# A change to a kernel

A Trainium2 kernel in Tile. Each change is traced through the code before it is run; then its result is given, and at the end why.

## The inputs

From the reference program:

~~~python
D_MODEL = 1024
BATCH = 1
SEQ = 256
DEPTH = 2
GRID_W = 64
CTX_LEN = 256
A_WIDTH = 512
A_GROUPS = 4
A_GROUP_DIM = A_WIDTH // A_GROUPS
A_CHUNK = 128
B_HEADS = 4
B_HEAD_DIM = 64
B_QK = B_HEADS * 2 * B_HEAD_DIM
B_V = B_HEADS * 2 * B_HEAD_DIM
Q_BLOCK = 128
ROPE_BASE = 10000.0
C_HEADS = 4
C_HEAD_DIM = 128
C_WIDTH = C_HEADS * C_HEAD_DIM
C_CONV = 3
GDN_CHUNK = 64
N_BRANCHES = 3
D_FF = 2816
FFN_CONV = 3
EPS = 1e-6
IN_SPLITS = (A_WIDTH, A_WIDTH, B_QK, B_QK, B_V, C_WIDTH, C_WIDTH, C_WIDTH, C_WIDTH,
             2 * C_HEADS, 2 * C_HEADS, N_BRANCHES * D_MODEL)
D_IN = sum(IN_SPLITS)
kernel_name = 'hybrid_gated_branch_diffusion_block'
~~~

The reference program's inputs, by name, type and shape:

~~~text
x: float32 [1, 256, 1024]
c: float32 [1, 1024]
ctx: float32 [1, 256, 1024]
c_ctx: float32 [1024]
w_mod: float32 [2, 1024, 6144]
b_mod: float32 [2, 6144]
norm1_g: float32 [2, 1024]
w_in: float32 [2, 1024, 7696]
sgu_norm_g: float32 [2, 4, 128]
sgu_w: float32 [2, 4, 128, 128]
sgu_b: float32 [2, 4, 128]
w_a_br: float32 [2, 512, 1024]
q_norm_g: float32 [2, 64]
k_norm_g: float32 [2, 64]
lambda_q1: float32 [2, 64]
lambda_k1: float32 [2, 64]
lambda_q2: float32 [2, 64]
lambda_k2: float32 [2, 64]
subln_g: float32 [2, 128]
w_b_br: float32 [2, 512, 1024]
conv_qkv_w: float32 [2, 3, 1536]
a_log: float32 [2, 2, 4]
dt_bias: float32 [2, 2, 4]
gdn_norm_g: float32 [2, 128]
w_c_br: float32 [2, 512, 1024]
w_o: float32 [2, 1024, 1024]
norm2_g: float32 [2, 1024]
w_up: float32 [2, 1024, 5632]
conv_ffn_w: float32 [2, 3, 5632]
w_down: float32 [2, 2816, 1024]
~~~

## The kernel

This version passes the check below. Parts that the changes do not touch are left out, as marked.

~~~python
import itertools
import math
from contextlib import ExitStack
import numpy as np
import concourse.bass as bass
import concourse.tile as tile
from concourse import mybir
F32 = mybir.dt.float32
F32R = mybir.dt.float32r
BF16 = mybir.dt.bfloat16
I32 = mybir.dt.int32
AF = mybir.ActivationFunctionType
# ... lines 13 to 15 left out
L = 2
D = 1024
NT = 512
SEQ = 256
DFF = 2816
# ... lines 21 to 27 stand in the diff
               ("alog", 8), ("dtb", 8), ("qg", 64), ("kg", 64)):
    PO[_n] = (_o, _o + _w)
    _o += _w
NP = _o
NPP = PO["cq"][0]
# ... lines 33 to 41 left out
def shape_constants():
    c = np.zeros((128, NCST), np.float32)
    def put(name, a):
        s, e = CO[name]
        c[:, s:e] = np.asarray(a, np.float32).reshape(128, e - s)
    p = np.arange(128)
    half, r = p // 64, p % 64
    put("ident", np.eye(128))
    put("ones", np.ones((128, 2)))
# ... lines 51 to 54 left out
    f = np.arange(64)
    triS, mE, mA, isf = (np.zeros((128, 2, n)) for n in (64, 64, 64, 4))
    for y in range(2):
        fwd = half == y
        put(f"tri{y}", same & np.where(fwd[:, None], low, up))
        if y == 0:
            put("sbo", same * np.where(fwd, -1.0, 1.0)[:, None])
        triS[:, y] = np.where(fwd[:, None], r[:, None] <= f, r[:, None] >= f)
        mE[:, y] = np.where(np.where(fwd[:, None], f >= r[:, None], f <= r[:, None]), 0.0, NEG)
        mA[:, y] = np.where(f < r[:, None], 0.0, NEG if y == 0 else -NEG)
# ... lines 65 to 70 left out
    put("eye4", np.tile(np.eye(32), (4, 1)))
    put("eye2", np.tile(np.eye(16), (8, 1)))
    nf = 16
    inv = (np.float32(10000.0) ** (-np.arange(nf, dtype=np.float32) / np.float32(nf))).astype(np.float32)
    t = np.arange(SEQ)
    row = (t // 64).astype(np.float32)[:, None] * inv
    col = (t % 64).astype(np.float32)[:, None] * inv
    cs, sn = np.zeros((SEQ, 2, 2, nf), np.float32), np.zeros((SEQ, 2, 2, nf), np.float32)
    for i, a in enumerate((row, col)):
        cs[:, i, 0] = cs[:, i, 1] = np.cos(a)
        sn[:, i, 0], sn[:, i, 1] = -np.sin(a), np.sin(a)
    put("cos", cs.reshape(2, 128, 64).transpose(1, 0, 2))
    put("sin", sn.reshape(2, 128, 64).transpose(1, 0, 2))
    return c
def host_layout(i):
    i = {k: np.asarray(v) for k, v in i.items()}
    f = np.ascontiguousarray
    o = {}
    both = np.concatenate([i["ctx"][0], i["x"][0]], 0)
# ... lines 90 to 96 stand in the diff
        return a.reshape(l, k // 128, 128, m // 128, 128).transpose(0, 3, 2, 1, 4)
    o["wfm"] = f(fm(np.concatenate([w[:, :, 3072:3584], w[:, :, 2560:3072], w[:, :, 3584:4608], w[:, :, 0:512],
                                    w[:, :, 4624:7696]], 2)))
    tm = np.concatenate([w[:, :, 1536:2048], w[:, :, 2048:2560], w[:, :, 1024:1536], w[:, :, 512:1024]], 2)
    o["wtm"] = f(tm.reshape(L, 2, 4, 128, 8, 256).transpose(0, 4, 1, 3, 2, 5))
    o["wba"] = f(w[:, :, 4608:4624].reshape(L, 8, 128, 16).transpose(0, 2, 1, 3))
    br = np.stack([i["w_a_br"], i["w_b_br"], i["w_c_br"]], 1)
    o["wbr"] = f(br.reshape(L, 3, 4, 128, 4, 2, 128).transpose(0, 1, 4, 3, 5, 2, 6))
    o["wo"] = f(fm(i["w_o"]))
    o["wup"] = f(fm(i["w_up"]))
    o["wdn"] = f(i["w_down"].reshape(L, 2, 11, 128, 8, 128).transpose(0, 1, 4, 3, 2, 5))
    o["sguw"] = f(i["sgu_w"].transpose(0, 3, 1, 2))
    o["sgub"] = f(np.broadcast_to(i["sgu_b"].reshape(L, 1, 512), (L, 128, 512)))
    pr = np.zeros((L, 128, NP), np.float32)
# ... lines 111 to 113 left out
    def cols(a):
        return a.reshape(L, -1, 128).transpose(0, 2, 1)
    def rep(a):
        return np.broadcast_to(a.reshape(L, 1, -1), (L, 128, a.reshape(L, -1).shape[1]))
    put("bmod", cols(i["b_mod"]))
    put("n1g", cols(i["norm1_g"]))
    put("n2g", cols(i["norm2_g"]))
    cq = i["conv_qkv_w"]
    put("cq", cols(np.concatenate([cq[:, :, 512:1024], cq[:, :, 0:512], cq[:, :, 1024:]], 2)))
# ... lines 123 to 126 left out
    for name, key in (("alog", "a_log"), ("dtb", "dt_bias")):
        a = i[key]
        sw = a[:, ::-1]
        put(name, np.concatenate([np.broadcast_to(a.reshape(L, 1, 8), (L, 64, 8)),
                                  np.broadcast_to(sw.reshape(L, 1, 8), (L, 64, 8))], 1))
    put("qg", rep(i["q_norm_g"]))
    put("kg", rep(i["k_norm_g"]))
    o["lam"] = f(rep(np.stack([i["lambda_q1"], i["lambda_k1"], i["lambda_q2"], i["lambda_k2"]], 1)))
# ... lines 135 to 137 left out
def steps(it, *counts):
    for n in counts:
        for _ in range(n):
            next(it, None)
        yield
# ... lines 143 to 147 left out
class _Kernel:
    def __init__(self, tc, a, out, es, dbg):
# ... lines 150 to 152 left out
        self.cp = pool("cp", 1)
        self.wp = pool("wp", 2)
        self.hp = pool("hp", 1)
        self.sp = pool("sp", 1)
        self.tp = pool("tp", 3)
# ... lines 158 to 162 left out
    def slot(self, i, name, shape, dt=F32):
        return self.sp.tile(shape, dt, tag=f"S{i}", name=name)
    def tmp(self, name, shape, dt=F32, tag="t2", bufs=None):
        return self.tp.tile(shape, dt, tag=tag, name=name, **({} if bufs is None else {"bufs": bufs}))
    def small(self, name, shape, tag=None, bufs=1):
        return self.cp.tile(shape, F32, tag=tag or name, name=name, bufs=bufs)
    BANKS = {"p": 2, "g": 3, "a": 2, "b": 1}
    def bank(self, tag, name):
        return self.ps.tile([128, 512], F32, tag=tag, name=name, bufs=self.BANKS[tag])
# ... lines 172 to 174 left out
    def P(self, l, name, j=None, n=1):
        s, e = PO[name]
        par = self.part[:, l, :] if e <= NPP else self.par[l]
        off = 0 if e <= NPP else NPP
        if j is None:
            return par[:, s - off:e - off]
        return par[:, s - off + j:s - off + j + n]
    def tt(self, out, a, b, op):
        self.nc.vector.tensor_tensor(out=out, in0=a, in1=b, op=op)
    def mul(self, out, a, b):
        self.tt(out, a, b, ALU.mult)
    def add(self, out, a, b):
        self.tt(out, a, b, ALU.add)
# ... lines 188 to 191 left out
    def stt(self, out, a, s, b, op0, op1):
        self.nc.vector.scalar_tensor_tensor(out=out, in0=a, scalar=s, in1=b, op0=op0, op1=op1)
    def act(self, out, a, f, scale=1.0, bias=0.0, **k):
        self.nc.scalar.activation(out, a, f, bias=bias, scale=scale, **k)
    def mm(self, out, lhsT, rhs, start=True, stop=True, **k):
        self.nc.tensor.matmul(out, lhsT, rhs, start=start, stop=stop, **k)
    def rsqrt(self, out, src, scale, bias, chain):
        nc = self.nc
        shape = list(out.shape)
        v, t = (self.cp.tile(shape, F32, tag="rsq" + n + chain, name="rsq" + n, bufs=1) for n in "vt")
        if bias is None:
            v = src
        elif isinstance(bias, float):
            self.ts(v, src, scale, bias, ALU.mult, ALU.add)
        else:
            self.stt(v, src, scale, bias, ALU.mult, ALU.add)
        self.ts(out.bitcast(I32), v.bitcast(I32), -0.5, float(0x5F3759DF), ALU.mult, ALU.add)
        self.mul(t, out, out)
        self.mul(t, t, v)
        self.stt(t, t, -10 / 3, t, ALU.add, ALU.mult)
        self.stt(out, t, 5.0, out, ALU.add, ALU.mult)
        self.mul(t, out, out)
        self.stt(t, t, -0.5 * 0.375 ** 3, v, ALU.mult, ALU.mult)
        self.stt(out, t, 1.5 * 0.375, out, ALU.add, ALU.mult)
    def split(self, hi, lo, src):
        self.act(hi, src, AF.Copy)
        self.sub(lo, src, hi.bitcast(F32))
    def wload(self, src, n):
        r = self.wp.tile([128, n], F32, tag="wr", name="wr", bufs=3)
        self.nc.sync.dma_start(out=r, in_=src)
        return r
    def wblock(self, src, n, step):
        hi, lo = [], []
        r = self.wload(src, n)
        for s in range(0, n, step):
            m = min(step, n - s)
            h = self.wp.tile([128, m], F32R, tag="wh", name="wh", bufs=4)
            o = self.wp.tile([128, m], F32R, tag="wl", name="wl", bufs=4)
# ... lines 230 to 233 left out
    def mm3(self, ps, wh, wl, xh, xl, first, last):
        self.mm(ps, wh, xh, start=first, stop=False)
        self.mm(ps, wl, xh, start=False, stop=False)
        self.mm(ps, wh, xl, start=False, stop=last)
    def proj_fm(self, src, kt, xh, xl, c0, ps):
        wh, wl = self.wblock(src, kt * 128, 512)
# ... lines 240 to 242 left out
    def first_load(self, srcs, i, j):
        r = self.wp.tile([128, 2, 512], F32, tag="wr", name="wr2", bufs=3)
# ... lines 245 to 247 left out
    def first_w(self, srcs, i, js):
        w = []
        for j in js:
            if j % 2 == 0:
                if (i, j) not in self.ahead:
                    self.first_load(srcs, i, j)
                r = self.ahead.pop((i, j))
            h, o = (self.wp.tile([128, 512], F32R, tag=t, name=t, bufs=4) for t in ("wh", "wl"))
# ... lines 256 to 258 left out
    def proj_first(self, srcs, xh, xl, c0, pss):
        n = NT - c0
        for i in range(2):
            for j0 in range(0, len(srcs), 4):
                js = range(j0, min(j0 + 4, len(srcs)))
                if i == 0 and j0 == 0:
                    next(self.rest, None)
                w = self.first_w(srcs, i, js)
                parts = ([0, 1], [2, 3]) if i == 0 and j0 == 0 else ([0, 1, 2, 3],)
                for ks in parts:
                    if i + j0 + ks[0] > 0:
                        next(self.rest, None)
                    order = [(k, j) for k in ks for j in js]
                    if i == 1:
                        order.sort(key=lambda t: t[1])
                    for k, j in order:
# ... lines 275 to 278 left out
    def run(self):
        nc = self.nc
        self.ahead, self.late, self.alt = {}, [], 0
        xf, N = self.start()
        xsrc = self.a["xT"]
        for l in range(L):
# ... lines 285 to 297 stand in the diff
                    nc.scalar.dma_start(out=xsrc[:, 4 * j:4 * j + 4], in_=xf.t[j])
        for m0, m1 in ((0, 4), (4, 6), (6, 7), (7, 8)):
            nc.sync.dma_start(out=self.out[:, m0:m1], in_=xf.t[m0 // 4][:, m0 % 4:(m1 - 1) % 4 + 1, 256:512])
    def load_par(self, l, eng=None):
        self.par[l] = self.cp.tile([128, NP - NPP], F32, tag="par", name="par")
        (eng or self.nc.scalar).dma_start(out=self.par[l], in_=self.a["par"][:, l, NPP:])
    def start(self):
        nc = self.nc
        cT = self.cp.tile([128, 8, 2], F32, tag="cT", name="cT")
        nc.sync.dma_start(out=cT, in_=self.a["cT"])
        self.cst0 = self.cp.tile([128, NFIRST], F32, tag="cst0", name="cst0")
        nc.sync.dma_start(out=self.cst0, in_=self.a["cst"][:, :NFIRST])
        self.part = self.cp.tile([128, L, NPP], F32, tag="part", name="part")
        nc.sync.dma_start(out=self.part, in_=self.a["par"][:, :, :NPP])
        xf = self.load_x(self.a["xT"], nc.sync, 2)
        self.par = {}
        self.sc = self.cp.tile([128, 8, 32], F32, tag="scond", name="scond")
        nc.vector.memset(self.sc, 0.0)
        self.act(self.sc[:, :, 0:2], cT, AF.Silu)
        self.modv = [self.small(f"modv{l}", [128, 48, 2]) for l in range(L)]
        self.nlam = {}
        self.wm = {}
        order = [(g, h) for gs in ((2, 0), (3, 1)) for h in range(2) for g in gs]
# ... lines 321 to 327 stand in the diff
        self.first = steps(mods, 0, 1)
        mods = steps(mods, 1, 2, 2, 2)
        N = self.norm_begin(0, 0, xf, 0, mods=mods)
        for k in range(8):
            self.norm_add(N, k)
        return xf, N
    def load_rest(self):
        nc = self.nc
        self.load_par(0, nc.sync)
        self.cst = self.cp.tile([128, NKEEP - NFIRST], F32, tag="cst", name="cst")
        nc.sync.dma_start(out=self.cst, in_=self.a["cst"][:, NFIRST:NKEEP])
        mk = self.tmp("mk", [128, 256])
        nc.sync.dma_start(out=mk, in_=self.a["cst"][:, NKEEP:])
        self.identb = self.cp.tile([128, 128], BF16, tag="identb", name="identb")
        nc.vector.tensor_copy(self.identb, self.C("ident"))
        self.maskb = self.cp.tile([128, 2, 128], BF16, tag="maskb", name="maskb")
        nc.vector.tensor_copy(self.maskb.rearrange("p a b -> p (a b)"), mk)
    def load_x(self, src, eng=None, step=4):
        t = [self.slot(4 + j, f"xf{j}", [128, 4, NT]) for j in range(2)]
        for j in range(2):
            for i in range(0, 4, step):
                (eng or self.nc.scalar).dma_start(out=t[j][:, i:i + step], in_=src[:, 4 * j + i:4 * j + i + step])
        return _Two(t)
    def lam(self, l):
        nc = self.nc
        lt = self.tmp("lamt", [128, 256])
        nc.scalar.dma_start(out=lt, in_=self.a["lam"][l])
        v = lt.rearrange("p (a b d) -> p a b d", a=2, b=2)
        pr = self.tmp("lamp", [128, 2, 64])
        s = self.small("lams", [128, 2])
        self.mul(pr, v[:, :, 0], v[:, :, 1])
        nc.vector.tensor_reduce(out=s, in_=pr, axis=AX.X, op=ALU.add)
        self.act(s, s, AF.Exp)
        li = 0.8 - 0.6 * math.exp(-0.3 * l)
# ... lines 362 to 386 stand in the diff
        mv = m4.rearrange("p (j b r) -> p b j r", b=4, r=32)
        pc = self.bank("b", "pmc")
        for b in range(4):
# ... lines 390 to 407 stand in the diff
            self.mod_product(pm[:, :256], self.wm.pop((g, h)))
            self.mod_finish(0, pm[:, :256], 4 * g + 2 * h, 2)
            yield
    def norm_begin(self, l, n, xf, c0, slots=(), mods=None):
        N = dict(l=l, n=n, xf=xf, c0=c0, mods=mods, s=24 * n)
        N["xn"] = _Two([self.slot(i, "xn", [128, 4, NT]) for i in slots]) if slots else xf
        N["a1"] = self.small(f"a1_{l}{n}", [128, 8, 2])
        N["hh"] = self.hp.tile([128, 8, NT], F32R, tag="hh", name="hh")
# ... lines 416 to 426 stand in the diff
    def norm_add(self, N, k):
        x, c0 = N["xf"], N["c0"]
        if k == 0:
            self.act(N["sum"], x[:, k, c0:], AF.Square)
        else:
            sq = self.tmp("sq", [128, NT - c0])
            self.act(sq, x[:, k, c0:], AF.Square)
            self.add(N["sum"], N["sum"], sq)
        if N["mods"] is None:
            for v, cs in self.halves(c0):
                self.nc.vector.tensor_scalar_mul(N["xn"][:, k, cs], x[:, k, cs], N["a1"][:, k, v:v + 1])
    def norm_end(self, N, fill=iter(())):
        c0, mods, hh, hl, xn, a1, s = (N[i] for i in ("c0", "mods", "hh", "hl", "xn", "a1", "s"))
        mv = self.modv[N["l"]]
        nt = (NT - c0) // 128
        halves = self.halves(c0)
        next(fill, None)
        pss = self.bank("b", "pss")
        for t in range(nt):
            self.mm(pss[:, t:t + 1], N["sum"][:, t * 128:t * 128 + 128], self.C("ones")[:, 0:1])
        rs = self.small("rs", [128, 4], bufs=2)
        self.rsqrt(rs[:, :nt], pss[:, :nt], 1.0 / D, EPS, "n")
        next(fill, None)
        pb = self.bank("a", "pb")
        for t in range(nt):
            self.mm(pb[:, 128 * t:128 * t + 128], rs[:, t:t + 1].to_broadcast([128, 128]), self.C("ident"))
        for k in range(8):
            if mods is None:
                self.mul(xn[:, k, c0:], xn[:, k, c0:], pb[:, :NT - c0])
                for v, cs in halves:
                    sh = mv[:, s + k, v:v + 1]
                    self.act(hh[:, k, cs], xn[:, k, cs], AF.Identity, bias=sh)
                    self.stt(hl[:, k, cs], xn[:, k, cs], sh, hh[:, k, cs].bitcast(F32), ALU.add, ALU.subtract)
        def rest():
            for k0 in range(0, 8, 2):
                if k0 < 4:
                    for k in (k0, k0 + 1):
                        self.mul(xn[:, k, c0:], xn[:, k, c0:], pb[:, :NT - c0])
                next(mods)
                self.norm_gain(N, k0, k0 + 2)
                for k in (k0, k0 + 1):
                    for v, cs in halves:
                        sc, sh = a1[:, k, v:v + 1], mv[:, s + k, v:v + 1]
                        if k0 < 4:
                            self.act(hh[:, k, cs], xn[:, k, cs], AF.Identity, scale=sc, bias=sh)
                            self.ts(xn[:, k, cs], xn[:, k, cs], sc, sh, ALU.mult, ALU.add)
                        else:
                            self.stt(xn[:, k, cs], xn[:, k, cs], sc, pb[:, cs], ALU.mult, ALU.mult)
                            self.act(hh[:, k, cs], xn[:, k, cs], AF.Identity, bias=sh)
                            self.stt(hl[:, k, cs], xn[:, k, cs], sh, hh[:, k, cs].bitcast(F32), ALU.add, ALU.subtract)
                    if k0 < 4:
                        self.sub(hl[:, k, c0:], xn[:, k, c0:], hh[:, k, c0:].bitcast(F32))
                yield
# ... lines 480 to 486 stand in the diff
        self.gdn_beta(g)
        with self.tc.high_priority(offset=AHEAD):
# ... lines 489 to 496 stand in the diff
        with self.tc.high_priority(offset=AHEAD):
            o = self.gdn_scan(g, U)
        if l == 0:
            self.lam(l)
        ya = self.sgu()
        z = self.gdn_z()
        if l > 0:
            self.lam(l)
        yb = self.attn_core()
        yacc = self.branch(0, self.parts(ya, "ya", 4, 5), None, False)
        with self.tc.high_priority(offset=AHEAD):
            yc = self.gdn_out(o, z)
        yacc = self.branch(2, self.parts(yc, "yc", 4, 5), yacc, False)
        yh, yl = self.branch(1, self.parts(yb, "yb", 7, 8), yacc, True)
        xf = self.load_x(xsrc)
        N = self.norm_begin(l, 1, xf, c0, (6, 7))
# ... lines 513 to 520 stand in the diff
    def resid(self, l, s, m, xf, p, c0, scale):
# ... lines 522 to 528 stand in the diff
            ps = slice(256 * v - c0, 256 * v - c0 + 256)
            self.stt(xf[:, m, cs], p[:, ps], gt[:, m, v:v + 1], xf[:, m, cs], ALU.mult, ALU.add)
    def parts(self, y, name, s0, s1):
        h = self.slot(s0, name + "h", [128, 4, NT], F32R)
        lo = self.slot(s1, name + "l", [128, 4, NT], F32R)
# ... lines 534 to 536 left out
    def branch(self, i, y, acc, final):
        l, c0 = self.l, self.c0
        yh, yl = y
        n = NT - c0
        if acc is None:
            acc = [self.slot((6, 1)[j], f"yacc{j}", [128, 4, NT]) for j in range(2)]
        if final:
            oh = [self.slot((9, 3)[j], f"yoh{j}", [128, 4, NT], F32R) for j in range(2)]
            ol = [self.slot((2, 10)[j], f"yol{j}", [128, 4, NT], F32R) for j in range(2)]
        wb = None
# ... lines 547 to 552 stand in the diff
                wb = self.wblock(self.a["wbr"][l, i, m // 2], 1024, 512)
            pb = self.bank("p", "pbr")
            for k in range(4):
                s = slice(k * 128, k * 128 + 128)
                self.mm3(pb[:, :n], wb[0][m % 2][:, s], wb[1][m % 2][:, s], yh[:, k, c0:], yl[:, k, c0:], k == 0, k == 3)
            dst = acc[m // 4][:, m % 4, c0:]
            if i == 0:
                self.stt(dst, sg, 1.0, pb[:, :n], ALU.add, ALU.mult)
            else:
                t = self.tmp("bt", [128, n])
                self.stt(t, sg, 1.0, pb[:, :n], ALU.add, ALU.mult)
                self.add(dst, dst, t)
            if final:
                self.split(oh[m // 4][:, m % 4, c0:], ol[m // 4][:, m % 4, c0:], dst)
        return (oh, ol) if final else acc
    def sgu(self):
        nc, l, c0 = self.nc, self.l, self.c0
        gu = self.slot(10, "gu", [128, 4, NT])
# ... lines 571 to 576 stand in the diff
        nc.scalar.dma_start(out=wT, in_=self.a["sguw"][l])
        nc.scalar.dma_start(out=bs, in_=self.a["sgub"][l].rearrange("p (g i) -> p g i", g=4))
        def use(gr, t0, p):
            gv = self.tmp("gv", [128, 2, 2, 128])
            self.act(gv, p.rearrange("p (t g c) -> p t g c", t=2, g=2), AF.Gelu_apprx_tanh)
            sq = self.tmp("gsq", [128, 2, 2, 128])
            self.act(sq, gv, AF.Square)
            ss = self.small("gss", [128, 2, 2], bufs=2)
            nc.vector.tensor_reduce(out=ss, in_=sq, axis=AX.X, op=ALU.add)
            self.rsqrt(ss, ss, 1.0 / 128, EPS, "s")
            self.mul(gv, gv, ss.unsqueeze(3).to_broadcast([128, 2, 2, 128]))
            self.late.append(lambda: mix(gr, t0, gv))
        def mix(gr, t0, gv):
            pm = self.bank("g", "pmix")
            pv = pm.rearrange("p (g t i) -> p g t i", g=2, t=2)
            for t in range(2):
                for g in range(2):
                    self.mm(pv[:, g, t], gv[:, t, g, :], wT[:, 2 * gr + g, :])
            for g in range(2):
                G = 2 * gr + g
                mx = self.tmp("mx", [128, 2, 128])
                self.stt(mx, pv[:, g], self.P(l, "sg", G), bs[:, G].unsqueeze(1).to_broadcast([128, 2, 128]),
                         ALU.mult, ALU.add)
# ... lines 600 to 605 left out
    def proj_tm(self, g, c0, use, ahead=False):
        pairs = range(c0 // 256, 2)
        pt = {i: self.bank("p", f"ptm{i}") for i in pairs}
        for kb in range(2):
            wh, wl = self.wblock(self.a["wtm"][self.l, g, kb].rearrange("p k m -> p (k m)"), 1024, 512)
            for i in pairs:
                for tt in range(2):
                    o = pt[i][:, 256 * tt:256 * tt + 256]
                    xs = slice((2 * i + tt) * 128, (2 * i + tt) * 128 + 128)
                    for kk in range(4):
# ... lines 616 to 618 left out
                        self.mm(o, self.hh[:, k, xs], wh[j][:, ws], start=f, stop=False, skip_group_check=True)
                        self.mm(o, self.hl[:, k, xs], wh[j][:, ws], start=False, stop=False, skip_group_check=True)
                        self.mm(o, self.hh[:, k, xs], wl[j][:, ws], start=False, stop=k == 7, skip_group_check=True)
# ... lines 622 to 627 left out
    def flush(self):
        while self.late:
            self.late.pop(0)()
    def attn_project(self):
        nc, l, c0 = self.nc, self.l, self.c0
        tabs = {}
        for nm in ("q", "k"):
            g = self.P(l, nm + "g")
            ct = self.small(f"ct{nm}", [128, 2, 64])
            st = self.small(f"st{nm}", [128, 2, 64])
            self.mul(ct, self.C("cos").rearrange("p (t d) -> p t d", t=2), g.unsqueeze(1).to_broadcast([128, 2, 64]))
# ... lines 639 to 643 left out
        qT = self.slot(7, "qhT", [128, 4, NT])
        kT = self.slot(8, "akT", [128, 4, NT])
        vB = self.slot(9, "vB", [128, 4, 512])
        self.aq, self.ak, self.av = qT, kT, vB
        self.qscale = self.small("qscale", [128, 4, 8])
        def use_qk(nm, dstT, gr):
            g, ct, st = tabs[nm]
            def use(t0, p):
                p8 = self.tmp("axq", [128, 2, 4, 64], tag="ta", bufs=3)
                self.act(p8, p.rearrange("p (t h d) -> p t h d", t=2, d=64), AF.Copy)
                sq = self.tmp("asq", [128, 2, 4, 64], tag="ta", bufs=3)
                self.act(sq, p8, AF.Square)
                ss = self.small("qkss", [128, 2, 4], bufs=2)
                nc.vector.tensor_reduce(out=ss, in_=sq, axis=AX.X, op=ALU.add)
                rs = self.small("qkrs", [128, 2, 4], bufs=2)
                self.rsqrt(rs, ss, 1.0 / 64, EPS, "q")
                xc = self.tmp("axc", [128, 2, 4, 64], tag="ta", bufs=3)
                if t0 == 0:
                    self.mul(xc, p8, g.unsqueeze(1).unsqueeze(1).to_broadcast([128, 2, 4, 64]))
                else:
                    xs = sq
                    self.mul(xc, p8, ct.unsqueeze(2).to_broadcast([128, 2, 4, 64]))
# ... lines 666 to 668 left out
                    for t in range(2):
                        for b in range(2):
                            self.mul(x5[:, t, :, :, b, :], p5[:, t, :, :, 1 - b, :],
                                     s5[:, t, :, b, :].unsqueeze(1).to_broadcast([128, 4, 2, 16]))
                    self.add(xc, xc, xs)
                if nm == "k":
                    self.mul(xc, xc, rs.unsqueeze(3).to_broadcast([128, 2, 4, 64]))
# ... lines 676 to 686 left out
        def one(w):
            gr = w % 2
            if w < 2:
                self.proj_tm(w, 0, use_qk("k", kT, gr), l == 0)
            elif w < 4:
                self.proj_tm(w, 0, lambda t0, p, gr=gr: self.act(
                    vB[:, t0:t0 + 2, 256 * gr:256 * gr + 256], p.rearrange("p (t c) -> p t c", t=2), AF.Copy))
# ... lines 694 to 699 stand in the diff
        yb = self.slot(2, "yb", [128, 4, NT])
        gain = self.small("subg", [128, 1], bufs=2)
        li = 0.8 - 0.6 * math.exp(-0.3 * l)
        nc.vector.tensor_scalar_mul(gain, self.P(l, "sub"), 1.0 - li)
        for t in range(c0 // 128, 4):
            nk = 256 if t < 2 else 512
            nq = nk // 128
            s0 = self.small("s0", [128, 4], bufs=2)
            ss = self.small("oss", [128, 4], bufs=2)
            on = self.tmp("on", [128, 4, 128], tag="ta", bufs=3)
            for h in range(4):
                pr = self.tp.tile([128, 2, 512], F32, tag="p4", name="pr", bufs=2)
                mx = self.small("mx2", [128, 2], bufs=3)
                sm = self.small("sm2", [128, 2], bufs=3)
                qs = self.qscale[:, t, 2 * h:2 * h + 2]
                pss = []
                for m in range(2):
                    p = self.bank("a", "psc")
                    self.mm(p[:, :nk], self.aq[64 * m:64 * m + 64, h, 128 * t:128 * t + 128],
# ... lines 719 to 721 left out
                self.stt(mx, mx, -1.0, qs, ALU.mult, ALU.mult)
                for m in range(2):
                    self.act(pr[:, m, :nk], pss[m][:, :nk], AF.Exp, scale=qs[:, m:m + 1], bias=mx[:, m:m + 1],
                             accum_out=sm[:, m:m + 1])
                w = self.small("w1", [128, 1], bufs=3)
                nc.vector.reciprocal(w, sm[:, 1:2])
                self.stt(w, w, sm[:, 0:1], self.nlam[l], ALU.mult, ALU.mult)
                nc.vector.tensor_copy(s0[:, h:h + 1], sm[:, 0:1])
                at = pr[:, 1, :nk]
                self.stt(at, pr[:, 1, :nk], w, pr[:, 0, :nk], ALU.mult, ALU.add)
                pT = self.bank("g", "paT")
                for j in range(nq):
                    nc.tensor.transpose(pT[:, 128 * j:128 * j + 128], at[:, 128 * j:128 * j + 128], self.C("ident"))
                aT = self.tmp("aT", [128, nk], tag="ta", bufs=3)
                self.act(aT, pT[:, :nk], AF.Copy)
                po = self.bank("g", "po")
                for j in range(nq):
                    self.mm(po[:, :128], aT[:, 128 * j:128 * j + 128],
                            self.av[:, j, 128 * h:128 * h + 128], start=j == 0, stop=j == nq - 1)
                self.act(on[:, h], po[:, :128], AF.Copy)
                self.act(aT[:, :128], on[:, h], AF.Square, accum_out=ss[:, h:h + 1])
# ... lines 743 to 745 left out
            self.mul(on, on, ss.unsqueeze(2).to_broadcast([128, 4, 128]))
# ... lines 747 to 749 left out
            self.act(yb[:, :, 128 * t:128 * t + 128], pT.rearrange("p (h t) -> p h t", h=4), AF.Copy,
                     scale=gain)
# ... lines 752 to 758 left out
    def to_tiles(self, dst, src, c0, f):
        d = dst[:, c0:].rearrange("p (s c t) -> p s c t", c=4, t=64)
        v = src.rearrange("p (s c t) -> p s c t", c=4, t=64)
        self.act(d[:, :, 0:2], v[:, :, 0:4:3], f)
        self.act(d[:, :, 2:4], v[:, :, 1:3], f)
    def conv3(self, p, l, name, j, nt, dst, c0):
        w = [self.P(l, name, i * nt + j) for i in range(3)]
        n = NT - c0
        self.act(dst, p[:, :n], AF.Copy, scale=w[1])
        d = dst.rearrange("p (s t) -> p s t", t=SEQ)
        q = p[:, :n].rearrange("p (s t) -> p s t", t=SEQ)
        self.stt(d[:, :, 1:], q[:, :, :SEQ - 1], w[0], d[:, :, 1:], ALU.mult, ALU.add)
        self.stt(d[:, :, :SEQ - 1], q[:, :, 1:], w[2], d[:, :, :SEQ - 1], ALU.mult, ALU.add)
    def gdn_conv(self, j, dst, cc, ssp, p=None):
        l = self.l
        if p is None:
            self.alt += 1
            p = self.bank(("pp", "pa")[l][self.alt % 2], "pqkv")
            self.proj_fm(self.a["wfm"][l, j], 8, self.hh, self.hl, cc, p)
            self.flush()
        t = self.tmp("cv", [128, NT - cc])
        self.conv3(p, l, "cq", j, 12, t, cc)
        d = dst[:, j % 4, :]
        self.to_tiles(d, t, cc, AF.Silu)
        if ssp is not None:
            sq = self.tmp("csq", [128, NT])
            self.act(sq[:, cc:], d[:, cc:], AF.Square)
            if self.late:
                self.late.pop(0)()
            self.late.append(lambda: sums(sq))
# ... lines 789 to 818 left out
        g.update(kT=kT, pq=pk[4:])
        return g
    def gdn_qv(self, g):
        l, c0 = self.l, self.c0
# ... lines 823 to 832 left out
        g.update(qT=qT, vT=vT)
# ... lines 834 to 853 left out
        nc, l, c0 = self.nc, self.l, self.c0
# ... lines 855 to 859 left out
        g.update(ktok=ktok, A=A, inT=inT)
# ... lines 861 to 889 left out
        self.mm(pe, self.identb, self.mask(w), start=False, stop=True)
# ... lines 891 to 894 left out
        nc, c0 = self.nc, self.c0
        vtok = self.slot(5, "vtok", [128, 4, 4, 128])
        qT, kT, inT = g["qT"], g["kT"], g["inT"]
        g.update(vtok=vtok)
# ... lines 899 to 912 left out
    def gdn_gates(self, pbt, rk, vk):
        nc, l = self.nc, self.l
        sm = lambda n: self.small("g_" + n, [128, 4, 8])
        src = pbt[:, 0:64].rearrange("p (t b d h) -> p t b d h", t=4, b=2, d=2)
# ... lines 917 to 928 left out
        self.act(e, e, AF.Exp, scale=-1.0)
# ... lines 930 to 981 left out
    def gdn_scan(self, g, U):
        nc, l, c0 = self.nc, self.l, self.c0
        S = self.tp.tile([128, 2, 4, 128], F32, tag="gS", name="gS", bufs=1)
        res = []
        for s in range(2):
            out_s = c0 == 0 or s == 1
            o = {}
            for step in range(4):
                y = step // 2
                P = step if y == 0 else 3 - step
# ... lines 992 to 994 left out
            for P in range(2):
# ... lines 996 to 999 left out
                sc = self.small("gosc", [128, 4], bufs=2)
# ... lines 1001 to 1009 left out
    def gdn_solve(self, g):
        nc, l, A = self.nc, self.l, g["A"]
        X = self.tp.tile([128, 32, 32], F32, tag="t4a", name="sX", bufs=1)
# ... lines 1013 to 1017 left out
        Lm = self.tp.tile([128, 32, 32], F32, tag="t4b", name="sL", bufs=1)
        T = self.tp.tile([128, 1024], F32, tag="t4c", name="sT", bufs=1)
# ... lines 1020 to 1028 left out
        LC = self.tp.tile([128, 32, 32], F32, tag="t4a", name="sLC", bufs=1)
        nc.vector.transpose(LC.rearrange("p i t -> p (i t)"), Lf)
        Lt = self.tp.tile([128, 32, 32], F32, tag="t4c", name="sLt", bufs=1)
        self.act(Lt, Lm.rearrange("p i c -> p c i"), AF.Copy)
        LR = self.tp.tile([128, 32, 32], F32, tag="t4b", name="sLR", bufs=1)
        nc.vector.transpose(LR.rearrange("p i t -> p (i t)"), Lt.rearrange("p c i -> p (c i)"))
        Z = self.tp.tile([128, 32, 32], F32, tag="t4c", name="sZ", bufs=1)
# ... lines 1036 to 1050 left out
        for a in range(2):
            for y in range(2):
                src = LCv if a == y else LRv
# ... lines 1054 to 1059 left out
        for hb in range(2):
            pu = self.bank("g", "pU2")
            for i in range(16):
                th = hb * 16 + i
                y = (th // 4) % 2
                for a in range(2):
# ... lines 1066 to 1068 left out
                    if a == y:
                        self.mm(o, LR[r, :, th], Z[r, th], tile_position=(64 * a, ro))
                    else:
                        self.mm(o, Z[r, th], LR[r, :, th], tile_position=(64 * a, ro))
# ... lines 1073 to 1078 left out
        for t in range(4):
            Ut = U[:, t].rearrange("p y h i -> p (y h) i")
            self.mul(Ut, Ut, g["r1"][:, t].unsqueeze(2).to_broadcast([128, 8, 64]))
        return U
    def gdn_step(self, q, U, S, t, y, first, out_s, o, P):
# ... lines 1084 to 1088 left out
        b128 = lambda n: q[n][:, t, hs].unsqueeze(2).to_broadcast([128, 4, 128])
        rhs = vtok[:, t]
        if not first:
            pk = self.bank("g", "pkS")
            for h in range(4):
                for a in range(2):
                    self.mm(pk[R[a], 128 * h:128 * h + 128], q["kT"][:, h, 128 * t + 64 * a:128 * t + 64 * a + 64], S[:, dirs[a], h, :])
            rhs = self.tmp("rhs", [128, 4, 128], tag="tg", bufs=4)
            for h in range(4):
                self.stt(rhs[:, h], pk[:, 128 * h:128 * h + 128], q["neG"][:, t, 4 * y + h:4 * y + h + 1], vtok[:, t, h],
                         ALU.mult, ALU.add)
        V = self.bank("g", "pV")
        for h in range(4):
            for a in range(2):
                self.mm(V[R[a], 128 * h:128 * h + 128], U[R[a], t, y, h, :], rhs[R[a], h, :])
        V4 = V.rearrange("p (h e) -> p h e", h=4)
        vn = self.tp.tile([128, 2, 4, 128], F32, tag="t4" + "abc"[(2 * t + y) % 3], name="vn", bufs=1)
        self.mul(vn[:, 1], V4, b128("tail"))
        if out_s:
            self.mul(vn[:, 0], V4, b128("r2"))
            if not first:
                pq = self.bank("g", "pq")
                for h in range(4):
                    for a in range(2):
                        ch = t * 128 + 64 * a
                        self.mm(pq[R[a], 128 * h:128 * h + 128], qT[:, h, ch:ch + 64], S[:, dirs[a], h, :])
            po = self.bank("g", "pgo")
            for h in range(4):
                for a in range(2):
                    self.mm(po[R[a], 128 * h:128 * h + 128], inT[R[a], t, y, h, :], vn[R[a], 0, h, :])
            po4 = po.rearrange("p (h e) -> p h e", h=4)
            if P not in o:
                o[P] = self.tp.tile([128, 4, 128], F32, tag="go", name="go", bufs=4)
                if first:
                    nc.vector.tensor_copy(o[P], po4)
                else:
                    self.mul(o[P], pq.rearrange("p (h e) -> p h e", h=4), b128("eG"))
                    self.add(o[P], po4, o[P])
            else:
                tq = self.tmp("tq", [128, 4, 128], tag="tg", bufs=4)
                self.mul(tq, pq.rearrange("p (h e) -> p h e", h=4), b128("eG"))
                self.add(o[P], po4, o[P])
                self.add(o[P], o[P], tq)
        for a in range(2):
            d = dirs[a]
            pS = self.bank("g", "pS")
            for h in range(4):
                self.mm(pS[:, 128 * h:128 * h + 128], ktok[R[a], t, h, :], vn[R[a], 1, h, :])
            if first:
                self.act(S[:, d].rearrange("p h e -> p (h e)"), pS, AF.Copy)
            else:
                for h in range(4):
                    self.stt(S[:, d, h], S[:, d, h], q["gts"][:, a, t, 4 * y + h:4 * y + h + 1],
                             pS[:, 128 * h:128 * h + 128], ALU.mult, ALU.add)
    def gdn_z(self):
        l, c0 = self.l, self.c0
        z = self.slot(3, "z", [128, 4, NT])
# ... lines 1146 to 1151 stand in the diff
    def gdn_out(self, outs, z):
        nc, l = self.nc, self.l
        for t, ot in outs:
            p = self.bank("b", "pgT")
            for h in range(4):
                nc.tensor.transpose(p[:, 128 * h:128 * h + 128], ot[:, h, :], self.C("ident"))
            pv = p.rearrange("p (h a t) -> p h a t", h=4, a=2)
            for h in range(4):
                zc = self.cols(z[:, h, :], t)
# ... lines 1161 to 1167 stand in the diff
            fh, fl = [], []
            for jj in range(11):
                j = hf * 11 + jj
                cv = []
                if j == 0:
                    ms = (0, 22, 1, 23)
                    first = {m: self.bank("pg"[m >= 22], "pup") for m in ms}
                    self.proj_first([self.a["wup"][l, m] for m in ms], hh, hl, c0,
                                    [first[m] for m in ms])
                for m in (j, 22 + j):
                    if m in first:
                        p = first[m]
                    else:
                        p = self.bank("pg"[m >= 22], "pup")
                        self.proj_fm(self.a["wup"][l, m], 8, hh, hl, c0, p)
# ... lines 1183 to 1189 stand in the diff
                    fh.append(self.slot((1, 6, 7)[jj // 4], "fh", [128, 4, NT], F32R))
                    fl.append(self.slot((8, 2, 3)[jj // 4], "fl", [128, 4, NT], F32R))
                self.split(fh[-1][:, jj % 4, :n], fl[-1][:, jj % 4, :n], cv[0])
# ... lines 1193 to 1200 stand in the diff
                                         kn * 128, 512)
                    for k in range(kn):
                        i, s = k // 4, slice(k % 4 * 128, k % 4 * 128 + 128)
                        kk = k0 + k
                        self.mm3(p[:, :n], wh[i][:, s], wl[i][:, s], fh[kk // 4][:, kk % 4, :n], fl[kk // 4][:, kk % 4, :n],
                                 kk == 0, kk == 10)
# ... lines 1207 to 1215 stand in the diff
        self.t = tiles
    def __getitem__(self, key):
        p, k, c = key
        return self.t[k // 4][p, k % 4, c]
def kernel(**inputs):
# ... lines 1221 to 1227 stand in the diff
        aps[n] = nc.dram_tensor(f"in_{n}_dram", v.shape, mybir.dt.from_np(v.dtype), kind="ExternalInput").ap()
    out = nc.dram_tensor("out_0_dram", (128, 8, SEQ), F32, kind="ExternalOutput").ap()
    with tile.TileContext(nc) as tc:
        body(tc, aps, out)
    r = run_bass_kernel_spmd(nc, [arrays], core_ids=[0])
    y = np.asarray(r.results[0]["out_0_dram"])
    return np.ascontiguousarray(y.transpose(2, 1, 0).reshape(1, SEQ, D))
~~~

## The check

Each version is built for the chip and then run in the instruction-level simulator with its race detector on. The run must end, and the outputs must be finite and agree with the reference within bounds. A version can fail by a data race, a semaphore race, a deadlock, NaN or inf, wrong values, a read of memory that it has not written, or a refusal by the build. The simulator fills memory that was never written with NaN and refuses most reads of bytes that still belong to an earlier tile. Tile gives a tile its slot at its first write; tiles of one tag take their slots in the order in which the code first writes them, while other ready work may be reordered; a deadlock over slots is found when the kernel is built.

## Change 1, to the kernel above

~~~diff
--- before.py
+++ after.py
@@ -21,7 +21,6 @@
 EPS = 1e-6
 NEG = -30000.0
 AHEAD = 300000
-FILL = (("p4", "p4"), ("t4a", "t4b"))
 PO = {}
 _o = 0
 for _n, _w in (("bmod", 48), ("n1g", 8), ("n2g", 8), ("cq", 36), ("cf", 132), ("sg", 4), ("sub", 1), ("gn", 1),
@@ -90,7 +89,9 @@
     o["xT"] = f(both.reshape(NT, 8, 128).transpose(2, 1, 0))
     cc = np.stack([i["c_ctx"], i["c"][0]], 0)
     o["cT"] = f(cc.reshape(2, 8, 128).transpose(2, 1, 0))
-    o["wmod"] = f(i["w_mod"].reshape(L, 8, 128, 12, 2, 256).transpose(0, 3, 4, 2, 1, 5))
+    o["wmod"] = f(i["w_mod"][0, :, :2048].reshape(8, 128, 4, 2, 256).transpose(2, 3, 1, 0, 4))
+    o["wmt"] = f(np.concatenate([i["w_mod"][0, :, 2048:], i["w_mod"][1]], 1).T.reshape(80, 128, 1024))
+    o["cB"] = f(np.broadcast_to(np.stack([i["c_ctx"], i["c"][0]], 0)[None], (128, 2, 1024)))
     w = i["w_in"]
     def fm(a):
         l, k, m = a.shape
@@ -285,13 +286,13 @@
             last = l == L - 1
             if l > 0:
                 self.load_par(l)
-            early = self.mod(1, (4, 5, 6), (5,), "g") if last else iter(())
-            hh, hl = self.norm_end(N, steps(early, 2, 3, 2) if last else self.first)
+            hh, hl = self.norm_end(N, iter(()) if last else self.first)
             c0 = 256 if last else 0
-            xf, N = self.mixer(l, hh, hl, xsrc, c0, early)
-            late = self.mod(l, (10, 11), (), "g")
-            hh, hl = self.norm_end(N, steps(late, 2, 3, 1))
-            N = self.ffn(l, hh, hl, xf, c0, itertools.chain(late, self.mod(1, range(4), (9, 10)) if not last else ()))
+            if not last:
+                self.mods = self.mod()
+            xf, N = self.mixer(l, hh, hl, xsrc, c0)
+            hh, hl = self.norm_end(N)
+            N = self.ffn(l, hh, hl, xf, c0)
             if not last:
                 xsrc = self.dp.tile([128, 8, NT], F32, tag="xs", name="xs")
                 for j in range(2):
@@ -321,7 +322,7 @@
         srcs = [self.a["wfm"][0, j] for j in range(6)]
         places = (1, 2, 3, 6, 7, 8, 9, 10)
         for n, loads in enumerate((((0, 0), (0, 2)), ((0, 4),), ((1, 0), (1, 2)), ())):
-            self.mod_ahead(0, order[2 * n:2 * n + 2], places[2 * n:2 * n + 2])
+            self.mod_ahead(order[2 * n:2 * n + 2], places[2 * n:2 * n + 2])
             for i, j in loads:
                 self.first_load(srcs, i, j)
         mods = self.mod_first(order)
@@ -362,25 +363,14 @@
         t = self.nlam[l] = self.small("nlam", [128, 1])
         self.sub(t, s[:, 1:2], s[:, 0:1])
         nc.vector.tensor_scalar_add(t, t, -li)
-    def mod_load(self, l, g, h, where):
-        src = self.a["wmod"][l, g, h]
-        if isinstance(where, int):
-            r = self.slot(where, "wm", [128, 8, 256])
-            self.nc.sync.dma_start(out=r, in_=src)
-            return [r[:, k] for k in range(8)]
-        r = []
-        n = 8 // len(where)
-        for i, tag in enumerate(where):
-            t = self.tp.tile([128, n, 256], F32, tag=tag, name="wm2", bufs={"p4": 2, "tg": 4, "go": 4, "ta": 3}.get(tag, 1))
-            self.nc.sync.dma_start(out=t, in_=src[:, n * i:n * i + n])
-            r += [t[:, k] for k in range(n)]
-        return r
-    def mod_ahead(self, l, which, places):
-        self.wm.update({w: self.mod_load(l, *w, p) for w, p in zip(which, places)})
+    def mod_ahead(self, which, places):
+        for (g, h), i in zip(which, places):
+            self.wm[g, h] = r = self.slot(i, "wm", [128, 8, 256])
+            self.nc.sync.dma_start(out=r, in_=self.a["wmod"][g, h])
     def mod_product(self, pm, r):
         for k in range(8):
             q = k % 4
-            self.mm(pm[32 * q:32 * q + 32, :], self.sc[:, k, :], r[k], start=k < 4, stop=k >= 4)
+            self.mm(pm[32 * q:32 * q + 32, :], self.sc[:, k, :], r[:, k], start=k < 4, stop=k >= 4)
     def mod_finish(self, l, pm, j, n):
         m4 = self.tmp("m4", [128, 128 * n])
         self.nc.vector.transpose(m4, pm)
@@ -390,18 +380,29 @@
             self.mm(pc[32 * b:32 * b + 32, 0:2 * n], self.C("eye4"), mv[:, b, :, 0:2], tile_position=(0, 32 * b))
         self.add(self.modv[l][:, j:j + n, :], pc[:, 0:2 * n].rearrange("p (j v) -> p j v", v=2),
                  self.P(l, "bmod", j, n).unsqueeze(2).to_broadcast([128, n, 2]))
-    def mod(self, l, groups, places, tag="a"):
-        at = itertools.cycle(places)
-        for g in groups:
-            pm = None
-            for h in range(2):
-                r = self.wm.pop((g, h), None) or self.mod_load(l, g, h, next(at))
-                if pm is None:
-                    pm = self.bank(tag, "pmod")
-                self.mod_product(pm[:, 256 * h:256 * h + 256], r)
-                yield
-            self.mod_finish(l, pm, 4 * g, 4)
+    def mod(self):
+        nc = self.nc
+        sb = self.cp.tile([128, 2, 1024], F32, tag="scb", name="scb")
+        nc.sync.dma_start(out=sb, in_=self.a["cB"])
+        self.act(sb, sb, AF.Silu)
+        for n in range(80):
+            l, j = (0, 16 + n) if n < 32 else (1, n - 32)
+            vs = (0, 1) if l == 0 or j < 16 else (1,)
+            w = self.wp.tile([128, 1024], F32, tag="wm", name="wmt", bufs=1)
+            nc.sync.dma_start(out=w, in_=self.a["wmt"][n])
+            if n % 4 == 0:
+                m4 = self.small("m4", [128, 4, 2], bufs=2)
+            for v in vs:
+                o = w if v else self.tmp("mj", [128, 1024], BF16)
+                nc.vector.scalar_tensor_tensor(out=o, in0=w, scalar=1.0, in1=sb[:, v], op0=ALU.mult, op1=ALU.mult,
+                                               accum_out=m4[:, n % 4, v:v + 1])
+            if n % 4 == 3:
+                self.add(self.modv[l][:, j - 3:j + 1, vs[0]:], m4[:, :, vs[0]:],
+                         self.P(l, "bmod", j - 3, 4).unsqueeze(2).to_broadcast([128, 4, len(vs)]))
             yield
+    def more(self, n=1):
+        for _ in range(n):
+            next(self.mods, None)
     def mod_first(self, order):
         for g, h in order:
             pm = self.bank("g", "pmod")
@@ -416,11 +417,12 @@
         N["hl"] = self.hp.tile([128, 8, NT], F32R, tag="hl", name="hl")
         N["sum"] = self.tmp("sqs", [128, NT - c0], tag="go", bufs=4)
         if mods is None:
-            self.norm_gain(N, 0, 8)
+            self.norm_gain(N, 0, 8, c0 // 256)
         return N
-    def norm_gain(self, N, k0, k1):
-        g = self.P(N["l"], "n2g" if N["n"] else "n1g", k0, k1 - k0).unsqueeze(2).to_broadcast([128, k1 - k0, 2])
-        self.stt(N["a1"][:, k0:k1], self.modv[N["l"]][:, N["s"] + 8 + k0:N["s"] + 8 + k1, :], 1.0, g, ALU.add, ALU.mult)
+    def norm_gain(self, N, k0, k1, v=0):
+        g = self.P(N["l"], "n2g" if N["n"] else "n1g", k0, k1 - k0).unsqueeze(2).to_broadcast([128, k1 - k0, 2 - v])
+        self.stt(N["a1"][:, k0:k1, v:], self.modv[N["l"]][:, N["s"] + 8 + k0:N["s"] + 8 + k1, v:], 1.0, g, ALU.add,
+                 ALU.mult)
     @staticmethod
     def halves(c0):
         return [(v, slice(256 * v, 256 * v + 256)) for v in range(c0 // 256, 2)]
@@ -480,7 +482,7 @@
         next(fill, None)
         self.rest = iter(()) if mods is None else rest()
         return hh, hl
-    def mixer(self, l, hh, hl, xsrc, c0, early):
+    def mixer(self, l, hh, hl, xsrc, c0):
         self.l, self.hh, self.hl, self.c0 = l, hh, hl, c0
         g = self.gdn_begin()
         self.gdn_qv(g)
@@ -489,8 +491,6 @@
             self.gdn_keys(g)
         with self.tc.high_priority(offset=AHEAD):
             U = self.gdn_solve(g)
-        for _ in itertools.chain(early, self.mod(l, range(4 + 3 * l, 10), ((5, 7, 8, 9), (5, 7, 8))[l])):
-            pass
         self.attn_project()
         with self.tc.high_priority(offset=AHEAD):
             self.gdn_intra(g)
@@ -513,8 +513,6 @@
         for m in range(8):
             p = self.bank("pg"[m % 2], "pwo")
             self.proj_fm(self.a["wo"][l, m], 8, _Two(yh), _Two(yl), c0, p)
-            if m == 1:
-                self.mod_ahead(l, ((10, 0), (10, 1), (11, 0), (11, 1)), (1, 8) + FILL)
             self.resid(l, 16, m, xf, p, c0, 0.5)
             self.norm_add(N, m)
         return xf, N
@@ -522,7 +520,8 @@
         if self._gt[0] != (l, s):
             gt = self.small("gt", [128, 8, 2], bufs=2)
             self._gt = (l, s), gt
-            self.nc.vector.tensor_scalar_mul(gt, self.modv[l][:, s:s + 8, :], scale)
+            v = c0 // 256
+            self.nc.vector.tensor_scalar_mul(gt[:, :, v:], self.modv[l][:, s:s + 8, v:], scale)
         gt = self._gt[1]
         for v in range(c0 // 256, 2):
             cs = slice(256 * v, 256 * v + 256)
@@ -547,6 +546,8 @@
         for m in range(8):
             pg = self.bank("p", "pg")
             self.proj_fm(self.a["wfm"][l, 20 + 8 * i + m], 8, self.hh, self.hl, c0, pg)
+            if l > 0 or i == 0 or i == 2 and m < 2:
+                self.more()
             sg = self.tmp("sg", [128, n])
             self.act(sg, pg[:, :n], AF.Tanh, scale=0.5)
             if m % 2 == 0:
@@ -571,6 +572,7 @@
         for m in range(4):
             p = self.bank("p", "pu")
             self.proj_fm(self.a["wfm"][l, 16 + m], 8, self.hh, self.hl, c0, p)
+            self.more(l == 0)
             self.act(gu[:, m, c0:], p[:, :NT - c0], AF.Gelu_apprx_tanh)
         wb = self.tp.tile([128, 2, 4, 128], F32, tag="gS", name="sguwb", bufs=1)
         wT, bs = wb[:, 0], wb[:, 1]
@@ -694,6 +696,7 @@
             else:
                 self.proj_tm(w, c0, use_qk("q", qT, gr), l == 0)
         for w in (2, 0, 3, 1, 4, 5):
+            self.more(l == 0)
             one(w)
     def attn_core(self):
         nc, l, c0 = self.nc, self.l, self.c0
@@ -1146,6 +1149,7 @@
         for m in range(4):
             p = self.bank("p", "pj")
             self.proj_fm(self.a["wfm"][l, 12 + m], 8, self.hh, self.hl, c0, p)
+            self.more(l == 0)
             self.flush()
             self.act(z[:, m, c0:], p[:, :NT - c0], AF.Silu)
         return z
@@ -1161,7 +1165,7 @@
                 self.stt(zc, pv[:, h], self.P(l, "gn"), zc, ALU.mult, ALU.mult)
         self.dump(f"yc{l}", z)
         return z
-    def ffn(self, l, hh, hl, xf, c0, mods):
+    def ffn(self, l, hh, hl, xf, c0):
         nc = self.nc
         n = NT - c0
         for hf in range(2):
@@ -1183,7 +1187,8 @@
                     t = self.tmp("fcv", [128, n], tag="ta", bufs=3)
                     self.conv3(p, l, "cf", m, 44, t, c0)
                     cv.append(t)
-                    next(mods, None)
+                if l == 0:
+                    self.more()
                 self.act(cv[0], cv[0], AF.Silu)
                 self.mul(cv[0], cv[0], cv[1])
                 if jj % 4 == 0:
@@ -1193,8 +1198,8 @@
             if hf == 1 and l + 1 < L:
                 N = self.norm_begin(l + 1, 0, xf, 0, (9, 10))
             for m in range(8):
-                if m == 2 and hf == 1 and l + 1 < L:
-                    self.mod_ahead(l + 1, ((4, 0), (4, 1), (5, 0), (5, 1), (6, 0)), FILL + (("t4c", "gS"), ("tg",) * 4, ("go", "go", "go", "ta")))
+                if l == 0:
+                    self.more(1 + hf)
                 p = self.bank("pg"[m % 2], "pdn")
                 for k0, kn in ((0, 8), (8, 3)):
                     wh, wl = self.wblock(self.a["wdn"][l, hf, m][:, k0:k0 + kn].rearrange("p k m -> p (k m)"),
@@ -1207,9 +1212,6 @@
                 self.resid(l, 40, m, xf, p, c0, 1.0)
                 if hf == 1 and l + 1 < L:
                     self.norm_add(N, m)
-            if hf == 0:
-                for _ in mods:
-                    pass
         return N if l + 1 < L else None
 class _Two:
     def __init__(self, tiles):
@@ -1221,7 +1223,7 @@
     import concourse.bacc as bacc
     from concourse.bass_utils import run_bass_kernel_spmd
     lay = host_layout(inputs)
-    nc = bacc.Bacc("TRN2", target_bir_lowering=False, num_devices=1)
+    nc = bacc.Bacc("TRN2", target_bir_lowering=False, num_devices=1, dynamic_dma_scratch_size=1024)
     arrays, aps = {}, {}
     for n, v in lay.items():
         arrays[f"in_{n}_dram"] = v
~~~

### Trace

**Step 1. Hunks in order.**
- `FILL` removed.
- Host: `wmod` becomes layer 0's first 2048 columns; new `wmt` (80,128,1024) and `cB` (128,2,1024).
- `run`: the old `mod` generators go; `self.mods = self.mod()` at l=0.
- `start`: `mod_ahead` loses its layer argument.
- `mod_load` removed; `mod_ahead` loads [128,8,256] slots; `mod_product` reads `r[:, k]`.
- `mod` is rewritten on the vector engine: tags `scb` (8 KiB), `wm` (4 KiB, one buffer), `m4` (two buffers), `mj` in `t2`. `more` is new.
- `norm_begin`/`norm_gain`: column start `v`.
- `mixer`: early loop and mid-`wo` `mod_ahead` removed.
- `resid`: `gt[:, :, v:]`.
- `more` calls in `branch`, `sgu`, `attn_project`, `gdn_z`, `ffn`; old `mods` drains in `ffn` removed.
- `Bacc(... dynamic_dma_scratch_size=1024)`.

**Step 2. Host layouts.** `w_mod[0, :, :2048].reshape(8,128,4,2,256).transpose(2,3,1,0,4)` gives [g,h,p,k,m], the old order for layer 0. `order` names g in 0..3 and h in 0..1, so `a["wmod"][g, h]` stays in range, and `r[:, k]` is [128,256], as the old list entry was.
For `wmt`, 4096 + 6144 = 10240 columns, transposed, make 80 tiles of 128 rows × 1024. Tile n=0 holds layer 0 columns 2048..2175, which is j=16: `(0, 16 + n)`. Tile 31 is j=47. Tile 32 is layer 1, j=0; tile 79 is j=47. Row p is output 128j+p, which agrees with `modv[:, j]` and `cols(b_mod)`. `cB` stacks c_ctx then c, the same v order as `cT`.

**Step 3. Is each modulation value made before its first read?** This is the main suspicion, since a short count reads unwritten `modv`. One `next` runs one n up to `yield`, and the `add` at n%4==3 lies before that yield.
Layer 0: `attn_project` calls six times (w = 2,0,3,1,4,5), `sgu` four (`range(True)` is one trip), `gdn_z` four: 14. `branch(0)` adds 8: 22. `branch(2)` adds m=0,1: 24. `branch(1)` adds none. So n=0..23 are done: j=16..39.
The next readers are `norm_begin(l, 1, ...)` (scale 32..39), `resid(l, 16, ...)` (16..23) and `norm_end` (shift 24..31). All are covered, the last group's add falling at n=23.

**Step 4. Layer 0 `ffn`.** The call stands in the `jj` loop, after the two-trip `m` loop, so 11 per half. Half 0: 24+11=35, so n=0..34 before `resid(l, 40, ...)`, which needs j=40..47, n=24..31. Eight calls of `more(1)` bring 43. Half 1: 11 more make 54, n=0..53, before `norm_begin(l + 1, 0, xf, 0, (9, 10))`, which needs layer 1 j=8..15, n=40..47. Shift j=0..7 is n=32..39. Then eight calls of `more(2)`: 70.

**Step 5. Layer 1.** `l > 0` makes every branch trip call: branch 0 reaches 78, and the first two trips of branch 2 reach 80. The remaining calls return None. All j through 47 exist before `resid(1, 16, ...)` and the second `norm_begin`. `self.mods` was assigned at l=0 before `mixer`, so no call precedes the attribute.

**Step 6. Columns left unwritten.** For layer 1, j≥16, `vs=(1,)`: only `m4[..., 1]` and `modv[1][:, j, 1]` are written. Does anyone read column 0? `m4[:, :, vs[0]:]` starts at 1. `norm_begin(l,1,...)` has c0=256 and passes `c0 // 256` = 1, so both the `modv` read and the `a1` write begin at 1. `halves(256)` yields v=1 only. `gt[:, :, v:]` is written from 1 and read by `range(c0 // 256, 2)`. Layer 1's first norm has c0=0 and reads both columns of j<16, where `vs=(0, 1)`. Nothing reads column 0 unwritten.

**Step 7. The vector instruction.** For v=0, `o` is `mj`, so `w` survives; for v=1 `o = w` is element-for-element in place, with `in0` F32 in the same positions. A partial overlap would be the hazard; this one is exact. Both SBUF inputs start at partition 0, so there is no quadrant mismatch. `accum_out` is an F32 [128,1] slice of `m4`. `mj` is BF16 and never read; the Trainium skill gives the vector engine FP32 internal compute, so the sum is expected before the output cast. That `accum_out` adds (rather than reusing op1) is not stated by the Trainium skill; this stays a residual risk. The `add` shapes are [128,4,2] or [128,4,1] on all three operands. Bias comes from `self.part`, since bmod lies before "cq".

**Step 8. Slots and deadlock.** `wm` has one buffer: DMA n+1 waits for the stt of n, which needs only `w`, `sb`, `m4` and, for v=0, a `t2` slot. `m4` is freed by an add that needs nothing later.
Could `mj` wait for a `t2` holder that waits behind it? In `gdn_z`, `more` comes before `flush()`, while `late` may hold `gv` tiles. Those are released by `mix`'s matmuls, which take no `t2` tile before them; `mx` comes after. Other ready work may be scheduled meanwhile, so `mj` gets its slot. In `branch`, `mj` precedes the `sg` of its trip and needs nothing from it. In `ffn`, `fcv` uses `ta`. The removed loads freed `p4`, `go`, `gS` and `tg` of holders, which only loosens those tags.

**Step 9. Removed PSUM use.** The old `mod` took banks "g" or "a"; the new one takes none. `mod_first` keeps its "g" bank and `mod_finish` its "b" bank. No wait is lost that Tile does not derive from tile accesses.

**Step 10. Space and scratch.** New SBUF is 8 KiB (`scb`) + 4 KiB (`wm`) + 64 B; `mj` at 2 KiB equals the existing [128,512] F32 `t2` size. The Trainium skill says the scratch carveout is 16 KiB per partition for SWDGE rings; lowering it to 1 KiB returns 15 KiB, more than the growth. All printed DMAs go through `nc.sync` or `nc.scalar`, which use no such ring. The full total cannot be formed because some tiles are in omitted lines.

**Step 11. Weighing.** Producer counts 24, 54 and 80 meet each consumer's need, the narrowed columns match, and the tags drain. The riskiest new access is the `modv[1]` read in `norm_begin(l + 1, 0, ...)`, closed by count 54 against n=47. Remaining risks are the semantics of `accum_out` and a builder objection to space or the bf16 output. The forecast is a pass.

Verdict before the run: it passes the check (chance of passing: 80 in 100).

### Result

The version passed the check. It also gave the right result on a Trainium2 chip.

## Why change 1 passed

A near version read memory that it had not written, or went out of bounds:

~~~text
RuntimeError: Attempt to read data for sbuf tensor modv0_90 (id: 12) accessed memory that's partially uninitialized
~~~

From that version to this one:

~~~diff
--- before.py
+++ after.py
@@ -547,5 +547,5 @@
             pg = self.bank("p", "pg")
             self.proj_fm(self.a["wfm"][l, 20 + 8 * i + m], 8, self.hh, self.hl, c0, pg)
-            if l == 0 and i == 0 or l > 0 and i < 2:
+            if l > 0 or i == 0 or i == 2 and m < 2:
                 self.more()
             sg = self.tmp("sg", [128, n])
~~~

The place most easily broken is the layer 0 count of `self.more()` calls before the second norm. `mod` fills `modv` in groups of four, at `if n % 4 == 3`, so rows j=36..39 exist only once n=23 has run, which takes 24 calls. `attn_project` makes 6, `sgu` 4, `gdn_z` 4 and `branch(0)` 8, together 22. The line `if l > 0 or i == 0 or i == 2 and m < 2:` adds two in `branch(2)`, giving exactly 24. Only then does `norm_begin(l, 1, xf, c0, (6, 7))` read `self.modv[N["l"]][:, N["s"] + 8 + k0:...]`, which is rows 32..39.

The near version's condition, `l == 0 and i == 0 or l > 0 and i < 2`, gives nothing in `branch(2)` at layer 0. It stops at 22 calls, n=0..21, so the add for j=36..39 has not been issued when `norm_gain` reads them. Its message names `modv0_90` as partially uninitialized. The message does not print the reading instruction, but the printed code leaves only `norm_gain`'s `stt`: the other readers of layer 0's `modv`, in `norm_end` and `resid`, take rows that are written by then even with 22 calls. Tile orders accesses that are written in the code, so it cannot supply a write issued after its reader.

The rule, that a value must be written before it is read, comes from the check and the message; the count comes from the code.

The trace in hindsight. The forecast was right. Step 3 decided it: 14, 22, 24 calls, with the last add at n=23, recounted and correct; the near version at 22 is what that step guarded against. Steps 4 and 5 recount correctly too (35, 43, 54, 70, 78, 80). No count is false, but step 11 misplaced the risk: the `modv[1]` read it calls the riskiest needs 48 calls and has 54, six to spare, while the layer 0 read of rows 32..39 needs 24 and has exactly 24, and that is where the near version failed. The pass settles two doubts for this kernel: the `accum_out` sum with `op1=ALU.mult` gives right values, on the chip as well, and the build accepts the BF16 `mj` output. It also shows that the space suffices, which step 10 could not total because some tiles are in left-out lines. Step 8's slot argument rested partly on such lines; the build found no deadlock.

To carry over. When a generator filling a table is advanced by calls scattered through a kernel, count the calls made before each reader against the last group that reader needs, including the step at which a grouped write is issued.
